# A change to a kernel

A Trainium2 kernel in raw Bass. Each change is traced through the code before it is run; then its result is given, and at the end why.

## The inputs

From the reference program:

~~~python
D_MODEL = 1024
BATCH = 1
SEQ = 256
DEPTH = 2
D_FF = 2816
EPS = 1e-6
NSA_HEADS = 8
NSA_KV_GROUPS = 2
HEAD_DIM = 64
NSA_WIDTH = NSA_HEADS * HEAD_DIM
KV_WIDTH = NSA_KV_GROUPS * HEAD_DIM
CMP_BLOCK = 32
CMP_STRIDE = 16
CMP_HIDDEN = 128
SLC_BLOCK = 64
RATIO = SLC_BLOCK // CMP_STRIDE
SLC_TOP_N = 16
WINDOW = 512
Q_BLOCK = 128
FORCE_BONUS = 1e4
CONV_WIDTH = 512
CONV_K = 3
IN_SIZES = (NSA_WIDTH, 3 * NSA_HEADS, KV_WIDTH, KV_WIDTH, KV_WIDTH, KV_WIDTH,
            KV_WIDTH, KV_WIDTH, CONV_WIDTH, CONV_WIDTH, CONV_WIDTH)
IN_COLS = sum(IN_SIZES)
IN_SPLITS = tuple(int(s) for s in np.cumsum(IN_SIZES)[:-1])
MIX_OUT = NSA_WIDTH + CONV_WIDTH
RWKV_HEAD = 64
RWKV_HEADS = D_MODEL // RWKV_HEAD
DECAY_LORA = 64
AAA_LORA = 64
GATE_LORA = 128
LNX_EPS = 64e-5
DEPTH_2 = 1
MEM_LEN = 256
SSD_HEADS = 16
SSD_HEAD_DIM = 64
SSD_INNER = SSD_HEADS * SSD_HEAD_DIM
SSD_GROUPS = 4
SSD_STATE = 128
SSD_CONV = 4
SSD_CHUNK = 128
ATT_HEADS = 16
ATT_HEAD_DIM = 64
KV_RANK = 256
def setup_inputs(seed=0):
    out = dict(first_inputs(seed))
    for name, value in second_inputs(seed + 1).items():
        if name != "x":
            out[name + "_2"] = value
    for name, value in third_inputs(seed + 2).items():
        if name != "x":
            out[name + "_3"] = value
    return out
def setup_inputs(seed=0):
    import zlib
    import numpy as np
    out = dict(_drawn_inputs(seed))
    spreads = {}
    factors = {'gla_b_gate_3': 3.42, 'gla_norm_3': 35.028, 'kv_norm_3': 23.006, 'swa_sinks_3': 64.0}
    for name, (base, spread) in spreads.items():
        noise = np.random.default_rng([zlib.crc32(name.encode()), seed]).standard_normal(out[name].shape)
        drawn = base * np.exp(spread * noise) if base else spread * noise
        out[name] = __import__('jax').numpy.asarray(drawn.astype(out[name].dtype))
    for name, factor in factors.items():
        out[name] = (out[name] * factor).astype(out[name].dtype)
    return out
~~~

## The kernel

This version passes the check below. Parts that the changes do not touch are left out, as marked.

~~~python
import itertools
from contextlib import ExitStack
import numpy as np
import concourse.bass as bass
from concourse import mybir
P = 128
D = 1024
FF = 2816
NF = FF // P
T1 = 256
T3 = 272
NPAR = 2
# ... lines 13 to 30 left out
COLS, NCOL = table(
# ... lines 32 to 34 left out
    + [(f"ln{i}_{s}_2", 8) for i in range(1, 5) for s in "gb"]
    + [("conv_w_2", 64), ("conv_b_2", 16), ("d_skip_2c", 8), ("ssd_norm_w_2", 8), ("kv_norm_w_2", 2)]
    + [("norm_gains_3", 96), ("kv_norm_3", 8), ("gla_b_gate_3", 4), ("gla_norm_3", 2)])
ROWS, NROW = table([("dt_bias_2", 16), ("a_log_2", 16), ("d_skip_2", 16), ("swa_sinks_3", 16)])
NEAR = 257
CSTS, NCST = table([
    ("ident", 128), ("ones", 128), ("half", 1), ("alibi", 512), ("alibi_cmp", 32), ("m64", 256), ("suf64", 128),
    ("chunk", 2), ("level", 320), ("mask64", 128), ("id64", 64), ("nlow", 64), ("nup", 64), ("tri128", 128), ("suf128", 128), ("swa", 288), ("swab", 128), ("cos", 272), ("sin", 272), ("turn", 128),
    ("reset", 272)])
def constants():
    c = np.zeros((P, NCST), np.float32)
# ... lines 46 to 51 left out
    put("ident", np.eye(P))
# ... lines 53 to 94 left out
def bc(ap, *shape):
    full = list(ap.shape) + list(shape)
    for _ in shape:
# ... lines 98 to 107 left out
class Line:
# ... lines 109 to 135 left out
    def mm(self, o, a, b, first=True, final=True, loose=False):
        return self.e.matmul(o, a, b, start=first, stop=final, skip_group_check=loose)
    def mm3(self, o, a, b, first=True, final=True, loose=False):
        self.mm(o, a[0], b[0], first, False, loose)
        self.mm(o, a[0], b[1], False, False, loose)
        return self.mm(o, a[1], b[0], False, final, loose)
    def tr(self, o, a, ident):
        return self.e.transpose(o, a, ident)
def p3(ap, k):
    return ap.rearrange("p (k t) -> p k t", k=k)
class Weights:
    def __init__(self, K):
        self.K, self.units = K, []
        self.raw, at = K.place("raw", NRAW * UNIT)
        self.lo_ = K.alias("lo", at, NRAW * UNIT)
        self.hi_, _ = K.place("hi", NHI * UNIT, F32R)
# ... lines 152 to 154 left out
        self.his, self.before, self.last = [], [], {}
    def add(self, *aps, spare=None, at=()):
        first, at = len(self.units), list(at)
        for i, ap in enumerate(aps):
            w, key = first + i, self.nring % NHI
# ... lines 160 to 168 left out
        return first
# ... lines 170 to 205 left out
            pe.wait_ge(self.cvp, w // 3 + 1)
        else:
            pe.wait_ge(self.cvl, w - w // 3 + 1)
    def used(self, w):
        return self.done, w + 1
class K:
    def __init__(self, nc, ctx, d, out):
        self.nc, self.ctx, self.d, self.out = nc, ctx, d, out
        self.sems, self.count, self.owns, self.nown = {}, {}, [], 0
        self.mem = self.hybrid = None
        self.at = (nc.sbuf_base + 63) // 64 * 64
        self.W = Weights(self)
        self.par, _ = self.place("par", NPAR * SLOT)
        self.cst, self.cols, self.rows = [self.place(n, w)[0] for n, w in
                                          (("cst", NCST), ("cols", NCOL + P), ("rows", NROW))]
        self.xT = p3(self.place("xT", 8 * T3)[0][:, :], 8)
        h, at = self.place("hT_hi", 8 * T3)
        self.Hf, self.H = p3(h[:, :], 8), p3(self.alias("hh", at, 8 * T3)[:, :], 8)
        l, at = self.place("hT_lo", 8 * T3)
        self.Lf, self.L = p3(l[:, :], 8), p3(self.alias("hl", at, 8 * T3)[:, :], 8)
        self.HL = (self.H, self.L)
        self.yT = p3(self.place("yT", 8 * T3)[0][:, :], 8)
        self.sq_, at = self.place("sq", 8 * T3)
        self.sq, self.sqR = p3(self.sq_[:, :], 8), p3(self.alias("sqr", at, 8 * T3)[:, :], 8)
        self.rstd = p3(self.place("rstd", 3 * T3)[0][:, :], 3)
        self.tmp = p3(self.place("tmp", 4 * T3)[0][:, :], 4)
        self.small, _ = self.place("small", 464)
        self.NA = (nc.sbuf_usable_end - self.at) // 4 // 16 * 16
        self.A, self.Aat = self.place("arena", self.NA)
# ... lines 235 to 240 stand in the diff
        return self.nc.alloc_sbuf_tensor_at(name, [P, n], dt, offset=at), at
    def alias(self, name, at, n, dt=F32R):
        return self.nc.alloc_sbuf_tensor_at(name, [P, n], dt, offset=at)
    def over(self, name, start, k, T):
        return p3(self.alias(name, self.Aat + 4 * start, k * T)[:, :], k)
    def carve(self, start=0):
        pos = self.pos = [start]
        def buf(n, *shape):
            v = self.A[:, pos[0]:pos[0] + n]
            pos[0] += n
# ... lines 251 to 271 left out
    def c(self, name, j=None, w=128):
        at, n = CSTS[name]
        if j is None:
            return self.cst[:, at:at + n]
        return self.cst[:, at + j * w:at + (j + 1) * w]
    def col(self, name, j):
        at = COLS[name][0] + j
        return self.cols[:, at:at + 1]
    def row(self, name):
        at, n = ROWS[name]
        return self.rows[:, at:at + n]
def tiles(T):
    return ((0, 0, P), (1, P, P)) + (((2, T1, T3 - T1),) if T == T3 else ())
class Enter:
    def __init__(self, K):
        self.K = K
# ... lines 288 to 290 left out
    def sp(self, sp):
        K, W = self.K, self.K.W
        W.load(sp, 0, 1)
        sp.e.dma_start(K.cols[:, 0:8], K.d["cols"][:, 0:8]).then_inc(self.cg, 16)
# ... lines 295 to 298 left out
        sp.e.dma_start(K.cst[:, 0:NEAR], K.d["cst"][:, 0:NEAR]).then_inc(self.cl, 16)
        sp.e.dma_start(K.cols[:, 8:], K.d["cols"][:, 8:]).then_inc(self.cl, 16)
# ... lines 301 to 305 left out
    def all(self, e):
        e.wait_ge(*self.gains())
        e.wait_ge(*self.loaded())
    def tables(self, pool):
        K, late = self.K, self.asked
# ... lines 311 to 313 left out
        pool.e.dma_start(K.cst[:, NEAR:NCST], K.d["cst"][:, NEAR:NCST]).then_inc(self.c2, 16)
        pool.e.dma_start(K.rows[:, :], K.d["rows"].broadcast_to([P, NROW])).then_inc(self.c2, 16)
    def have(self, e):
        e.wait_ge(self.c2, 32)
# ... lines 318 to 327 left out
        self.K, self.prev, self.ol = K, prev, K.sem("out")
# ... lines 329 to 343 left out
class Norm:
    def __init__(self, K, T, mult, add, bank, sq=None):
        self.K, self.T, self.mult, self.add, self.bank = K, T, mult, add, bank
        self.sq = K.sq if sq is None else sq
# ... lines 348 to 350 left out
        self.out = K.ps[bank + 1][:, 0:T]
    def sums(self, pe, parts, first=True, final=True):
        K, ps = self.K, self.K.ps[self.bank]
        last = len(parts) - 1
        for i, (k, ready) in enumerate(parts):
            pe.wait_ge(*ready)
            for m, c, n in tiles(self.T):
                t = pe.mm(ps[0:n, m:m + 1], self.sq[:, k, c:c + n], K.ones[:, 0:1], first and i == 0 and m == 0,
                          final and i == last, True)
        if final:
            t.then_inc(self.sum.h, 1)
    def variance(self, dve, over=None, then=None):
        ps = self.K.ps[self.bank]
# ... lines 364 to 381 left out
    def spread(self, pe):
        K = self.K
        pe.wait_ge(*self.rs(0))
        for m, c, n in tiles(self.T):
            t = pe.mm(self.out[:, c:c + n], self.r[0:n, m:m + 1].broadcast_to([n, P]), K.ident[0:n, 0:n])
        t.then_inc(self.spr.h, 1)
class RmsExit:
    BANK = 6
    def __init__(self, K, T, down, gain, j, half, over=None, sq=None):
        self.K, self.T, self.down, self.over = K, T, down, over
        self.sq = K.sq if sq is None else sq
        self.gain = lambda k: K.col(gain, j * 8 + k)
        f = 4.0 if half else 1.0
        self.norm = Norm(K, T, f / D, f * 1e-6, self.BANK, self.sq)
        self.y, self.ysq, self.pr, self.xu = [K.sig(*a) for a in (("y", 8), ("ysq", 8), ("pair", 3), ("xu", 8))]
        down.early = self.early
    def early(self, pe, n):
        if n == 6:
            pe.wait_ge(*self.y(0))
            self.norm.sums(pe, [(0, self.pr(0))], True, False)
# ... lines 402 to 409 stand in the diff
            act.wait_ge(*self.down.bank(n))
            act.act(self.sq[:, n, 0:T], self.down.ps(n)[:, 0:T], ACT.Square).then_inc(self.ysq.h, 1)
            if n in (1, 4):
                self.K.W.hi(act, self.down.upto(4 + n // 4))
    def dve(self, dve):
        K, T = self.K, self.T
        for n in range(8):
            if n == 6:
                self.norm.variance(dve, self.over)
            dve.wait_ge(*self.ysq(n))
            dve.cp(K.yT[:, n, 0:T], self.down.ps(n)[:, 0:T]).then_inc(self.y.h, 1)
            if n in (1, 3, 5):
                k = n - 1
                dve.tt(self.sq[:, k, 0:T], self.sq[:, k, 0:T], self.sq[:, k + 1, 0:T], ALU.add).then_inc(self.pr.h, 1)
# ... lines 424 to 433 left out
        K, T = self.K, self.T
# ... lines 435 to 441 left out
class LayerExit:
    def __init__(self, K, T, down, n, half):
        self.K, self.T, self.down, self.n = K, T, down, n
        self.f = 2.0 if half else 1.0
        self.norm = Norm(K, T, 1.0 / D, self.f * self.f * 1e-5, 6)
        self.y, self.mn, self.yc, self.ysq, self.pr = [
            K.sig(*a) for a in (("y", 8), ("mean", 1), ("yc", 8), ("ysq", 8), ("pair", 3))]
        self.yn, self.xa = K.sig("yn", 8), K.sig("xa", 8)
        self.mean = down.ps(2)
    def means(self, pe):
        K, T = self.K, self.T
        pe.wait_ge(*self.y(2))
        for k in range(8):
            pe.wait_ge(*self.y(k))
            t = pe.mm(self.mean[:, 0:T], K.ones, K.yT[:, k, 0:T], k == 0, k == 7)
        t.then_inc(self.mn.h, 1)
# ... lines 458 to 466 stand in the diff
        for k in range(8):
            act.wait_ge(*self.yc(k))
            act.act(K.sq[:, k, 0:T], K.yT[:, k, 0:T], ACT.Square).then_inc(self.ysq.h, 1)
    def dve(self, dve):
        K, T = self.K, self.T
        for n in range(8):
            dve.wait_ge(*self.down.bank(n))
            dve.stt(K.yT[:, n, 0:T], K.xT[:, n, 0:T], ALPHA * self.f, self.down.ps(n)[:, 0:T],
                    ALU.mult, ALU.add).then_inc(self.y.h, 1)
            if n in (2, 4):
# ... lines 477 to 479 left out
        for k in range(8):
            y = K.yT[:, k, 0:T]
            dve.stt(y, self.mean[:, 0:T], -1.0 / D, y, ALU.mult, ALU.add).then_inc(self.yc.h, 1)
            if k in (3, 5, 7):
                i = k - 3
                dve.wait_ge(*self.ysq(i + 1))
                dve.tt(K.sq[:, i, 0:T], K.sq[:, i, 0:T], K.sq[:, i + 1, 0:T], ALU.add).then_inc(self.pr.h, 1)
# ... lines 487 to 493 left out
        K, T = self.K, self.T
# ... lines 495 to 498 left out
        K, T = self.K, self.T
# ... lines 500 to 504 left out
class Lazy:
    def __init__(self, K, T, prev, gain, j, kept=True, led=False, bank=4):
        self.K, self.T, self.prev, self.led = K, T, prev, led
        self.lead = None
        self.gain = lambda k: K.col(gain, j * 8 + k)
        self.hh, self.hl, self.sq, self.pr = [K.sig(*a) for a in (("hh", 8), ("hl", 8), ("sq", 8), ("pair", 4))]
        if kept:
            self.rs = K.sig("rstd", 1)
        self.norm = Norm(K, T, 1.0 / D, 1e-6, bank)
        self.start = isinstance(prev, Enter)
        self.var, self.after = K.small[:, 0:3], 4e-6
    def act(self, act):
        K, T = self.K, self.T
        if self.start:
            act.wait_ge(*K.enter.gains())
# ... lines 520 to 522 left out
            K.enter.all(act)
# ... lines 524 to 535 left out
    def square(self, act, k):
        act.act(self.K.sq[:, k, 0:self.T], self.K.xT[:, k, 0:self.T], ACT.Square).then_inc(self.sq.h, 1)
    def dve(self, dve):
        K, T = self.K, self.T
        if self.start:
            dve.wait_ge(*K.enter.gains())
# ... lines 542 to 548 left out
        if self.start:
            K.W.lo(dve, 4)
            K.enter.all(dve)
# ... lines 552 to 554 left out
        K, T = self.K, self.T
        dve.stt(K.L[:, k, 0:T], K.xT[:, k, 0:T], self.gain(k), K.H[:, k, 0:T].bitcast(F32),
                ALU.mult, ALU.subtract).then_inc(self.hl.h, 1)
    def variance(self, dve):
        K, T = self.K, self.T
        for k in (0, 2, 4, 6):
            dve.wait_ge(*self.sq(k + 1))
            dve.tt(K.sq[:, k, 0:T], K.sq[:, k, 0:T], K.sq[:, k + 1, 0:T], ALU.add).then_inc(self.pr.h, 1)
        self.norm.variance(dve, then=(self.var, self.after))
# ... lines 564 to 572 left out
        self.K, self.T, self.prev, self.lead = K, T, lead, lead
        self.gain = lambda k: K.col(gain, j * 8 + k)
        self.hh, self.hl, self.rs = [K.sig(*a) for a in (("hh", 8), ("hl", 8), ("rstd", 1))]
        self.norm, self.start = lead.entry.norm, False
# ... lines 577 to 593 left out
        self.K, self.T, self.prev = K, T, prev
        self.hh, self.hl = K.sig("hh", 8), K.sig("hl", 8)
    def act(self, act):
        K, T = self.K, self.T
# ... lines 598 to 604 left out
        K, T = self.K, self.T
# ... lines 606 to 612 left out
            dve.tt(K.L[:, k, 0:T], K.xT[:, k, 0:T], K.H[:, k, 0:T].bitcast(F32),
                   ALU.subtract).then_inc(self.hl.h, 1)
    def pool(self, pool):
        self.prev.upd_pool(pool)
class Full:
    def __init__(self, K, T, prev, gain, j=0, parts=True):
        self.K, self.T, self.prev, self.parts = K, T, prev, parts
        self.gain = lambda k: K.col(gain, j * 8 + k)
        self.sq, self.wh = K.sig("sq", 8), K.sig("whole", 8)
        if parts:
# ... lines 623 to 630 stand in the diff
            self.prev.upd_act(act, k)
            act.wait_ge(*self.prev.x(k))
            act.act(K.sq[:, k, 0:T], K.xT[:, k, 0:T], ACT.Square).then_inc(self.sq.h, 1)
        for k in range(8 * self.parts):
            act.wait_ge(*self.wh(k))
            act.act(K.H[:, k, 0:T], K.sq[:, k, 0:T], ACT.Copy).then_inc(self.hh.h, 1)
    def dve(self, dve):
        K, T = self.K, self.T
        for k in range(8):
            self.prev.upd_dve(dve, k)
        self.norm.variance(dve)
        dve.wait_ge(*self.norm.spr(0))
        for k in range(9):
            if k < 8:
                dve.wait_ge(*self.prev.x(k))
                dve.stt(K.sq[:, k, 0:T], K.xT[:, k, 0:T], self.gain(k), self.norm.out,
                        ALU.mult, ALU.mult).then_inc(self.wh.h, 1)
            if k and self.parts:
                dve.wait_ge(*self.hh(k - 1))
                dve.tt(K.L[:, k - 1, 0:T], K.sq[:, k - 1, 0:T], K.H[:, k - 1, 0:T].bitcast(F32),
# ... lines 651 to 654 left out
class Down:
    BANKS = (6, 7, 0, 1, 2, 3, 4, 5)
    def __init__(self, K, T, name, src, nk, ready, free=None, spare=()):
        self.K, self.T, self.src, self.nk, self.ready, self.free = K, T, src, nk, ready, free
        self.u = K.W.add(*[K.d[name][j] for j in range(nk)], spare=spare, at=range(nk - len(spare), nk))
        self.after = self.u + nk
# ... lines 661 to 668 left out
    def bank(self, n):
        return self.fin(n) if n < 7 else self.K.W.used(self.u + self.nk - 1)
    def pe(self, pe):
        K, T, nk = self.K, self.T, self.nk
# ... lines 673 to 698 left out
class Ffn:
    def __init__(self, K, T, wg, wu, wd, entry, exit_):
        self.K, self.T, self.entry = K, T, entry
# ... lines 702 to 713 left out
    def firsts(self, pe, u, banks):
        K, T = self.K, self.T
        for k in range(8):
            pe.wait_ge(*self.entry.hh(k))
            for i, bank in enumerate(banks):
                K.W.need(pe, u + i)
                hi, lo = K.W.col(u + i, k)
                pe.mm(bank[:, 0:T], hi, K.H[:, k, 0:T], k == 0, False)
                pe.mm(bank[:, 0:T], lo, K.H[:, k, 0:T], False, False)
            pe.wait_ge(*self.entry.hl(k))
            for i, bank in enumerate(banks):
                t = pe.mm(bank[:, 0:T], K.W.col(u + i, k)[0], K.L[:, k, 0:T], False, k == 7)
# ... lines 726 to 728 left out
        K, T = self.K, self.T
# ... lines 730 to 733 left out
    def pe(self, pe):
        K, T = self.K, self.T
# ... lines 736 to 747 left out
        if start:
            K.enter.all(pe)
        if self.lazy and not lead:
            self.entry.norm.sums(pe, [(2 * i, self.entry.pr(i)) for i in range(4)])
# ... lines 752 to 769 left out
        K, T, W, u = self.K, self.T, self.K.W, self.u
# ... lines 771 to 794 left out
        K, T, W, u = self.K, self.T, self.K.W, self.u
# ... lines 796 to 818 left out
    def pool(self, pool):
        K, W, u = self.K, self.K.W, self.u
        self.entry.pool(pool)
        W.lo_pool(pool, u + 8)
        if u == 0:
            K.enter.all(pool)
        if self.lazy:
            self.entry.root(pool)
        for j in range(NF):
            W.lo_pool(pool, u + max(2 * j + 7, 9))
            if j == 2 and u == 0:
                K.enter.tables(pool)
# ... lines 831 to 841 left out
class Param:
    def __init__(self, K, slot, *loads):
        self.K, self.slot, self.loads = K, slot, loads
        self.name = f"par{slot}"
        K.count[self.name] = K.count.get(self.name, 0) + 16 * len(loads)
        self.v = K.count[self.name]
    def view(self, i=0):
        off, w, p0, p1, _ = self.loads[i]
        return self.K.par[p0:p1, self.slot * SLOT + off:self.slot * SLOT + off + w]
    def load(self, pool):
        for i, (_, _, _, _, src) in enumerate(self.loads):
            pool.e.dma_start(self.view(i), src).then_inc(self.K.sem(self.name), 16)
    def have(self):
        return self.K.sem(self.name), self.v
class Mixer:
    def lin(self, pe, u, ps, src, T, ready=None):
# ... lines 858 to 864 left out
    def first(self, pe, u, banks, src, T, high, low):
        W = self.K.W
        for k in range(8):
            pe.wait_ge(*high(k))
            for i, bank in enumerate(banks):
                W.need(pe, u + i)
                for j, w in enumerate(W.col(u + i, k)):
                    pe.mm(bank[:, 0:T], w, src[0][:, k, 0:T], k == j == 0, False)
            pe.wait_ge(*low(k))
            for i, bank in enumerate(banks):
                t = pe.mm(bank[:, 0:T], W.col(u + i, k)[0], src[1][:, k, 0:T], False, k == 7)
                if k == 7:
                    t.then_inc(W.done, 1)
class Nsa(Mixer):
    def __init__(self, K, entry, exit_):
        K.begin()
        self.K, self.entry = K, entry
# ... lines 882 to 886 left out
        self.kp = [buf(2 * T1, 2, T1) for _ in range(2)]
# ... lines 888 to 894 left out
        spare = [K.alias(f"nsas{i}", K.Aat + 4 * (K.pos[0] + UNIT * i), UNIT)[:, :] for i in range(3)]
# ... lines 896 to 910 left out
        self.sc, self.mx, self.ex, self.pr, self.tr, self.pta, self.pv, self.oh, self.ol = [
# ... lines 912 to 917 left out
    def bank(self, j):
        return self.K.ps[j % 4]
    def pe(self, pe):
        K, W, ps, ev = self.K, self.K.W, self.K.ps, self.ev
        src = K.HL
        self.entry.pe(pe)
        self.first(pe, self.u, ps[0:4], src, T1, self.entry.hh, self.entry.hl)
        wg = p3(self.pg.view(), 8)
        pe.wait_ge(*self.pg.have())
        for m in range(2):
            for k in range(8):
                t = pe.mm(ps[4][:, m * 24:m * 24 + 24], K.sq[:, k, m * P:(m + 1) * P], wg[:, k, :], k == 0, k == 7)
        t.then_inc(self.gt.h, 1)
        for j in range(4, 20):
            pe.wait_ge(*ev(j - 4))
            self.lin(pe, self.u + j, self.bank(j), src, T1)
# ... lines 934 to 961 left out
    def hidden(self, pe, s):
        w1 = self.pw[s].view().rearrange("p (j n) -> p j n", j=16)
        pe.wait_ge(*self.pw[s].have())
# ... lines 965 to 970 left out
    def compressed(self, pe, s):
        K = self.K
        w2 = K.cols[:, NCOL:NCOL + P]
# ... lines 974 to 981 left out
        K, m, u = self.K, w // 4, w % 4
# ... lines 983 to 997 left out
        K = self.K
# ... lines 999 to 1008 left out
    def few_turn(self, pe):
        pe.wait_ge(*self.fp(0))
        for i in range(4):
            for h in range(4):
                t = pe.tr(self.few_bank(i)[0:15, h * P:(h + 1) * P], self.S3[:, i // 2, i % 2 * 4 + h, 0:15],
                          self.K.ident)
# ... lines 1015 to 1017 left out
    def turn(self, pe, w):
        K, m, u = self.K, w // 4, w % 4
        pe.wait_ge(*self.pr(w))
# ... lines 1021 to 1024 left out
        for r in range(2):
            h, b = 2 * u + r, K.ps[5 + r]
            for x in range(2):
                for c in range(m + 1):
                    at = (x * (m + 1) + c) * P
                    t = pe.tr(b[:, at:at + P], self.S[:, h, x, c * P:(c + 1) * P], K.ident)
        t.then_inc(self.tr.h, 1)
    def values(self, pe, w):
        K, m, u = self.K, w // 4, w % 4
# ... lines 1034 to 1048 left out
    def act(self, act):
        K, W, ps, ev = self.K, self.K.W, self.K.ps, self.ev
        self.entry.act(act)
        for j in range(22):
            act.wait_ge(*W.used(self.u + j))
            p = self.bank(j)
            if j < 4:
                act.act(self.qT[:, j, :], p[:, 0:T1], ACT.Copy, scale=0.125).then_inc(ev.h(j), 1)
            elif j in (6, 7):
                for i in range(2):
                    rows, k = p[64 * i:64 * i + 64, 0:T1], self.kD[("ks", "kw")[j - 6]]
                    act.act(k[0:64, i, :], rows, ACT.Copy)
                    t = act.act(k[64:128, i, :], rows, ACT.Copy)
# ... lines 1062 to 1120 left out
    def dve(self, dve):
        K, W, ps, ev = self.K, self.K.W, self.K.ps, self.ev
        self.entry.dve(dve)
        K.enter.have(dve)
        dve.mark(dve.e.memset(self.z[:, :, 0:2], 0.0))
        dve.wait_ge(*self.gt(0))
        for j in range(22):
            dve.wait_ge(*W.used(self.u + j))
            p = self.bank(j)
            if j in (4, 5):
                k = self.kp[j - 4]
                for i in range(2):
                    rows = p[64 * i:64 * i + 64, :]
                    dve.cp(k[0:64, i, 0:T1], rows[:, 0:T1])
                    t = dve.cp(k[64:128, i, 0:T1 - 1], rows[:, 1:T1])
# ... lines 1136 to 1168 left out
    def blocks(self, dve, s):
        K = self.K
# ... lines 1171 to 1173 left out
        for x in range(2):
            t = dve.tt(self.E[:, s, 8 * x:8 * x + 8], kv4[:, 0:16:2, :, x:x + 15],
                       bc(K.cols[:, pe_at + 8 * x:pe_at + 8 * x + 8], 2, 15), ALU.add)
        t.then_inc(self.cE.h, 1)
    def keep(self, dve, s):
        K = self.K
# ... lines 1180 to 1188 left out
        K, z, t = self.K, self.z, self.K.tmp[:, c, 0:T1]
# ... lines 1190 to 1207 left out
        K = self.K
# ... lines 1209 to 1234 left out
    def rowmax(self, dve, w):
        K, m, u = self.K, w // 4, w % 4
        nk = P * (m + 1)
        mx, _ = self.st[u]
# ... lines 1239 to 1249 left out
    def probs(self, dve, w):
        m, u = w // 4, w % 4
        nk = P * (m + 1)
        _, den = self.st[u]
# ... lines 1254 to 1264 left out
        t.then_inc(self.pr.h, 1)
    def pool(self, pool):
        W = self.K.W
        pool.wait_ge(*self.K.enter.loaded())
        self.K.enter.tables(pool)
# ... lines 1270 to 1280 left out
class Rwkv(Mixer):
    C0 = float(np.exp(np.float64(-0.5)))
    EVERY, HOPS, NB, NS = 5, 23, 8, 5
    def __init__(self, K, entry, exit_):
        K.begin()
        self.K, self.entry = K, entry
# ... lines 1287 to 1302 left out
        hf, lf, y, sq, tmp = [flat(v) for v in (K.Hf, K.Lf, K.yT, K.sq, K.tmp)]
# ... lines 1304 to 1307 left out
        self.T = [s[:, 1536:2048].rearrange("p (i x c) -> p i x c", i=2, x=4) for s in slots]
        self.ex = [v[:, 0:1024].rearrange("p (i c) -> p i c", i=4) for v in (y, sq)]
        self.vec = [v[:, 1024:2048].rearrange("p (i c) -> p i c", i=4) for v in (y, sq)]
# ... lines 1311 to 1330 left out
        names = ("p0", "ex", "vd", "vp", "t0", "ara", "bkd", "s0", "m4", "l0", "tm", "tt", "gt", "ge", "mv", "y0",
                 "ysq", "yvar", "ypow", "y1", "y2")
# ... lines 1333 to 1339 left out
        spare = [K.alias(f"rws{i}", K.Aat + 4 * (2048 + UNIT * i), UNIT)[:, :] for i in range(3)]
# ... lines 1341 to 1346 left out
    def reg(self, buf, i):
        m, _, cs = self.at(i)
# ... lines 1349 to 1369 left out
    def project(self, pe, n, banks, more=None):
        K, W = self.K, self.K.W
        x = self.xm[n]
        for q in range(8):
# ... lines 1374 to 1384 left out
            if more:
                more(q)
    def projected(self, n, b):
        return self.pd(3 * n + b) if b < 3 else self.K.W.used(self.u + 8 * n + 7)
    def pe(self, pe):
        K, ps = self.K, self.K.ps
# ... lines 1391 to 1393 left out
        pe.wait_ge(*self.p1.have())
# ... lines 1395 to 1403 left out
        pe.wait_ge(*self.p2.have())
# ... lines 1405 to 1424 left out
    def pe_hop(self, pe, i, s):
        K, ps = self.K, self.K.ps
# ... lines 1427 to 1444 left out
        elif s == 1:
            pe.wait_ge(*self.vd(i))
            for x in range(4):
                for u in range(2):
                    at = x % 2 * 256 + u * P
                    t = pe.tr(ps[x // 2][:, at:at + P], self.vec[ln][:, x, u * P:(u + 1) * P], K.ident)
# ... lines 1451 to 1462 left out
        elif s == 3:
# ... lines 1464 to 1469 left out
            if i == 0:
                pe.wait_ge(*self.pg.have())
# ... lines 1472 to 1534 left out
        elif s == 22 and m:
            b = self.Sb(i, 0)
            pe.wait_ge(*self.y2(i))
            for q in range(2):
                for mm in range(2):
                    at = (2 * q + mm) * P
                    t = pe.tr(b[:, at:at + P], self.r[:, mm, (2 * hg + q) * P:(2 * hg + q + 1) * P], K.ident)
# ... lines 1542 to 1610 left out
        K, ps, C0 = self.K, self.K.ps, self.C0
# ... lines 1612 to 1653 left out
    def dve(self, dve):
        K, W, T = self.K, self.K.W, T1
        self.entry.dve(dve)
        K.enter.have(dve)
        h, xx = K.sq, K.yT
# ... lines 1659 to 1691 left out
    def mix_part(self, dve, n):
        K, q = self.K, n % 8
        dve.stt(K.tmp[:, q % 4, 0:T1], K.yT[:, q, 0:T1], K.col("l1_mu", (2, 0, 3)[n // 8] * 8 + q), K.sq[:, q, 0:T1],
# ... lines 1695 to 1698 left out
        K, q = self.K, n % 8
# ... lines 1700 to 1708 left out
    def keys(self, dve):
# ... lines 1710 to 1716 left out
        dve.wait_ge(*self.pk.have())
# ... lines 1718 to 1744 left out
        K, ps = self.K, self.K.ps
        m, hg, cs = self.at(i)
        ln, sl = i % 2, i % self.NS
        T, M4 = self.T[sl], self.M4[sl]
# ... lines 1749 to 1836 left out
    def pool(self, pool):
        W = self.K.W
        pool.wait_ge(*self.K.enter.loaded())
        self.K.enter.tables(pool)
        self.K.enter.have(pool)
# ... lines 1842 to 1858 left out
    def pool_hop(self, pool, i, s):
        K = self.K
# ... lines 1861 to 1863 left out
        if s == 0:
# ... lines 1865 to 1878 left out
            if i < 2:
                pool.turn()
                pool.wait_ge(*self.pg.have())
# ... lines 1882 to 1888 left out
        elif s == 20:
# ... lines 1890 to 1894 left out
            pool.wait_ge(*self.pn.have())
# ... lines 1896 to 1908 left out
class Hybrid(Mixer):
    def __init__(self, K, entry, exit_):
        K.begin()
        K.hybrid = self
        self.K, self.entry = K, entry
        d, sg = K.d, K.own
        self.pt = Param(K, 0, (0, 256, 0, P, d["tokw"]), (256, 512, 0, P, d["kidx"]))
        cols = [("xbc", 16), ("z_2", 8), ("g_ssd", 8), ("ckv", 2), ("qidx", 8)]
        self.u = K.W.add(*[d[n][j] for n, c in cols for j in range(c)])
# ... lines 1918 to 1970 left out
        self.s1, self.mx, self.ex, self.pr, self.tr, self.pta, self.pv, self.oh, self.ol = [
# ... lines 1972 to 1974 left out
        self.mm, self.ma, self.mh, self.ml = [sg("hy_" + x, 8) for x in ("mm", "ma", "mh", "ml")]
        spare = [K.alias(f"hys{i}", K.Aat + 4 * (a3 + 2048 + UNIT * i), UNIT)[:, :] for i in range(3)]
# ... lines 1977 to 1981 left out
    def bank(self, j):
# ... lines 1983 to 1985 left out
    def pe(self, pe):
        K, W, ps, ev = self.K, self.K.W, self.K.ps, self.ev
        self.first(pe, self.u, ps[0:4], K.HL, T1, self.entry.hh, self.entry.hl)
        tw, kw = [p3(self.pt.view(i), 8) for i in range(2)]
        pe.wait_ge(*self.pt.have())
# ... lines 1991 to 1997 left out
        for j in range(4, 42):
            pe.wait_ge(*ev(j - (4 if j < 16 else 2)))
            self.lin(pe, self.u + j, self.bank(j), K.HL, T1)
# ... lines 2001 to 2056 left out
    def cumulate(self, pe):
        K, ps = self.K, self.K.ps
        pe.wait_ge(*self.avd(0))
        K.enter.have(pe)
# ... lines 2061 to 2063 left out
    def turn_x(self, pe, i):
# ... lines 2065 to 2070 left out
        for q in range(4):
            pe.wait_ge(*self.sx(4 * hf + q))
            t = pe.tr(self.K.ps[2 + i][:, q * P:(q + 1) * P], self.xs[:, 4 * hf + q, m * P:(m + 1) * P], self.K.ident)
        t.then_inc(self.xtr.h, 1)
    def turn_b(self, pe):
        pe.wait_ge(*self.t0(0))
        for q in range(4):
            pe.wait_ge(*self.sx(8 + q))
            t = pe.tr(self.K.ps[6][:, q * P:(q + 1) * P], self.BC[:, q, 0:P], self.K.ident)
# ... lines 2080 to 2091 left out
    def group(self, pe, n):
        m, gr = n // 4, n % 4
        tc = slice(m * P, (m + 1) * P)
        G, L, _ = self.gbanks(n)
# ... lines 2096 to 2123 left out
    def y_sums(self, pe):
        K = self.K
        for j in range(8):
            pe.wait_ge(*self.yq(j))
            for m in range(2):
                at = 2 * (j // 2) + m
                t = pe.mm(K.ps[2][:, at:at + 1], K.sq[:, j, m * P:(m + 1) * P], K.ones[:, 0:1],
                          j == 0 and m == 0, j == 7, True)
        t.then_inc(self.ysum.h, 1)
    def y_spread(self, pe):
        K = self.K
        pe.wait_ge(*self.yw(0))
        for b in range(2):
            for x in range(4):
                t = pe.mm(K.ps[3 + b][:, x * P:(x + 1) * P],
                          self.nr[:, 4 * b + x:4 * b + x + 1].broadcast_to([P, P]), K.ident)
            t.then_inc(self.ysp.h, 1)
    def c_sums(self, pe):
        K = self.K
# ... lines 2143 to 2156 left out
        W, ps = self.K.W, self.K.ps
# ... lines 2158 to 2173 left out
        W, ps = self.K.W, self.K.ps
# ... lines 2175 to 2190 left out
        K, m, u = self.K, w // 8, w % 8
# ... lines 2192 to 2200 left out
    def turn(self, pe, w):
        K, m, u = self.K, w // 8, w % 8
        pe.wait_ge(*self.pr(w))
# ... lines 2204 to 2207 left out
        for r in range(2):
            for c in range(m + 1):
                at = (r * (m + 1) + c) * P
                t = pe.tr(K.ps[4 + w % 2][:, at:at + P], self.S[:, w % 4, r, c * P:(c + 1) * P], K.ident)
        t.then_inc(self.tr.h, 1)
    def values(self, pe, w):
        K, m, u = self.K, w // 8, w % 8
# ... lines 2215 to 2225 left out
    def act(self, act):
        K, W, ps, ev = self.K, self.K.W, self.K.ps, self.ev
# ... lines 2228 to 2231 left out
        for j in range(43):
            if j < 42:
                if not 32 <= j < 34:
                    act.wait_ge(*W.used(self.u + j))
                    p = self.bank(j)[:, 0:T1]
# ... lines 2237 to 2255 left out
            if j == 2:
# ... lines 2257 to 2262 left out
                K.enter.have(act)
# ... lines 2264 to 2282 left out
            if 29 < j < 34:
                for q in (2 * (j - 30), 2 * (j - 30) + 1):
                    act.wait_ge(*self.yz(q))
                    act.act(K.sq[:, q, 0:T1], self.yss[:, q, :], ACT.Square).then_inc(self.yq.h, 1)
# ... lines 2287 to 2363 left out
    def dve(self, dve):
        K, W, ps, ev = self.K, self.K.W, self.K.ps, self.ev
        self.entry.dve(dve)
        K.enter.have(dve)
        self.steps(dve)
        dve.mark(dve.e.memset(self.uu[:, :, 0:3], 0.0))
        for j in range(43):
# ... lines 2371 to 2374 left out
            elif 32 <= j < 34:
                dve.wait_ge(*W.used(self.u + j))
                dve.cp(self.cT[:, j - 32, :], self.bank(j)[:, 0:T1]).then_inc(ev.h(j), 1)
# ... lines 2378 to 2456 left out
        for k in range(8):
            dve.wait_ge(*self.dssd.bank(k))
# ... lines 2459 to 2482 left out
        for k in range(9):
            if k < 8:
                dve.wait_ge(*self.datt.bank(k))
# ... lines 2486 to 2503 left out
        K = self.K
# ... lines 2505 to 2518 left out
        K, u, v = self.K, self.uu[:, j % 4, :], self.K.tmp[:, j % 4, 0:T1]
# ... lines 2520 to 2526 left out
    def decay(self, dve, n):
        K, m, gr = self.K, n // 4, n % 4
        G, L, _ = self.gbanks(n)
# ... lines 2530 to 2551 left out
        K = self.K
# ... lines 2553 to 2580 left out
    def rowmax(self, dve, w):
        K, m, u = self.K, w // 8, w % 8
        nk = P * (m + 1)
        mx, _ = self.st[w % 4]
        S = self.S[:, w % 4, :, 0:nk]
# ... lines 2586 to 2595 left out
    def probs(self, dve, w):
        nk = P * (w // 8 + 1)
        _, den = self.st[w % 4]
# ... lines 2599 to 2604 left out
        t.then_inc(self.pr.h, 1)
    def pool(self, pool):
        K, W = self.K, self.K.W
        pool.wait_ge(*K.enter.loaded())
        K.enter.tables(pool)
# ... lines 2610 to 2635 left out
class Mem(Mixer):
    def __init__(self, K, entry, exit_):
        K.begin()
        self.K, self.entry = K, entry
# ... lines 2640 to 2646 left out
        spare = [K.alias(f"mes{i}", K.Aat + 4 * (10240 + UNIT * i), UNIT)[:, :] for i in range(3)]
# ... lines 2648 to 2654 left out
        self.sc, self.mx, self.ex, self.pr, self.tr, self.pta, self.pv, self.oh, self.ol = [
# ... lines 2656 to 2659 left out
    def bank(self, j):
        return self.K.ps[2 + j % 4 if j < 8 else j % 2]
    def pe(self, pe):
        K, W, ps, ev = self.K, self.K.W, self.K.ps, self.ev
# ... lines 2664 to 2709 left out
    def turn(self, pe, w):
        pe.wait_ge(*self.pr(w))
# ... lines 2712 to 2727 left out
        K, W, ps, ev = self.K, self.K.W, self.K.ps, self.ev
# ... lines 2729 to 2763 left out
        K, W, ps = self.K, self.K.W, self.K.ps
# ... lines 2765 to 2794 left out
    def early_act(self, act):
        act.wait_ge(*self.pm.have())
# ... lines 2797 to 2799 left out
    def early_dve(self, dve):
        mem = p3(self.pm.view(), 8)
        dve.wait_ge(*self.pm.have())
# ... lines 2803 to 2806 left out
    def rowmax(self, dve, w):
        mx, _ = self.st[w]
        dve.wait_ge(*self.sc(w))
        dve.redneg(mx, self.K.ps[2 + w % 2][:, 0:T1], ALU.max).then_inc(self.mx.h, 1)
    def probs(self, dve, w):
        _, den = self.st[w]
# ... lines 2813 to 2816 left out
        dve.ts(s, s, den, None, ALU.mult).then_inc(self.pr.h, 1)
    def pool(self, pool):
        K, W = self.K, self.K.W
        pool.wait_ge(*K.enter.loaded())
# ... lines 2821 to 2830 left out
class Enter3:
    def __init__(self, K, prev):
        self.K, self.prev = K, prev
        self.pm = Param(K, 0, (0, P, 0, P, K.d["meta_tokens_3"]))
        self.mc = K.sig("metac", 1)
        K.T = T3
# ... lines 2837 to 2845 left out
    def dve(self, dve):
        K = self.K
        dve.wait_ge(*self.pm.have())
        dve.cp(K.xT[:, :, T1:T3], p3(self.pm.view(), 8)).then_inc(self.mc.h, 1)
    def pool(self, pool):
        pool.wait_ge(*self.K.enter.loaded())
# ... lines 2852 to 2865 left out
class Gla(Mixer):
# ... lines 2867 to 2870 left out
        self.K, self.entry = K, entry
        d, sg, T = K.d, K.own, T3
# ... lines 2873 to 2900 left out
    def pe(self, pe):
        K, ps, ev, T = self.K, self.K.ps, self.ev, T3
# ... lines 2903 to 2905 left out
        pe.wait_ge(*self.pl.have())
# ... lines 2907 to 2939 left out
        K = self.K
# ... lines 2941 to 2948 left out
        K = self.K
# ... lines 2950 to 2990 left out
    def sums(self, pe, h):
        K = self.K
        pe.wait_ge(*self.oq(h))
        pe.wait_ge(*(self.ov(h - 1) if h else self.ac(3)))
        for i in range(2):
            for m, c, n in TILES:
                t = pe.mm(K.ps[2][0:n, 384 + m:385 + m], self.o2[:, i, c:c + n], K.ones[:, 0:1],
                          i == 0 and m == 0, i == 1, True)
        t.then_inc(self.osm.h, 1)
    def spread(self, pe, h):
        K = self.K
# ... lines 3002 to 3008 left out
        K, W, ps, ev, T = self.K, self.K.W, self.K.ps, self.ev, T3
# ... lines 3010 to 3066 left out
    def part(self, act, h):
# ... lines 3068 to 3070 left out
        K, W, ps, ev, T = self.K, self.K.W, self.K.ps, self.ev, T3
# ... lines 3072 to 3168 left out
        K, T = self.K, T3
# ... lines 3170 to 3180 left out
    def pool(self, pool):
        K, W = self.K, self.K.W
        pool.wait_ge(*K.enter.loaded())
# ... lines 3184 to 3205 left out
class Rope:
    def __init__(self, K, n, name, sig):
        self.K = K
        self.qs, self.rm, self.t1, self.t2 = [sig(name + "_" + s, n) for s in ("in", "rot", "cos", "sin")]
    def pe(self, pe, j, src, bank):
        pe.wait_ge(*self.qs(j))
        pe.mm(bank[:, 0:T3], self.K.c("turn"), src).then_inc(self.rm.h, 1)
# ... lines 3213 to 3215 left out
    def dve(self, dve, j, t2, bank, sin):
        dve.wait_ge(*self.rm(j))
        dve.tt(t2, bank[:, 0:T3], sin, ALU.mult).then_inc(self.t2.h, 1)
# ... lines 3219 to 3223 left out
        self.K, self.entry, self.exit = K, entry, self
        T = T3
# ... lines 3226 to 3238 left out
        K, W, T = self.K, self.K.W, T3
# ... lines 3240 to 3258 left out
        K = self.K
# ... lines 3260 to 3276 left out
        K, r = self.K, self.entry.norm.r
# ... lines 3278 to 3287 left out
        K, ps = self.K, self.K.ps
# ... lines 3289 to 3301 left out
        K, W = self.K, self.K.W
# ... lines 3303 to 3322 left out
class Swa(Mixer):
# ... lines 3324 to 3326 left out
        self.K, self.entry = K, entry
        sg, T = K.own, T3
# ... lines 3329 to 3347 left out
        self.sc, self.mx, self.ex, self.pr, self.tr, self.pta, self.pv, self.oh, self.ol = [
            K.sig(x, 16) for x in ("scores", "rowmax", "exps", "probs", "turned", "pta", "pv", "oh", "ol")]
# ... lines 3350 to 3361 left out
        K, ps, T = self.K, self.K.ps, T3
# ... lines 3363 to 3398 left out
        K = self.K
# ... lines 3400 to 3410 left out
        K = self.K
# ... lines 3412 to 3416 left out
        K = self.K
# ... lines 3418 to 3437 left out
    def turn(self, pe, w):
        b = self.K.ps[4]
        pe.wait_ge(*self.pr(w))
# ... lines 3441 to 3472 left out
        K, W, ps, T = self.K, self.K.W, self.K.ps, T3
# ... lines 3474 to 3507 left out
    def query(self, act, j, bank):
# ... lines 3509 to 3511 left out
        act.act(self.qs[:, j % 4, :], bank[:, 0:T3], ACT.Copy, scale=0.125).then_inc(self.rope.qs.h, 1)
# ... lines 3513 to 3521 left out
        K, W, ps, T = self.K, self.K.W, self.K.ps, T3
# ... lines 3523 to 3570 left out
    def rowmax(self, dve, w):
        K, m = self.K, w % 2
        mx, _ = self.st[w]
        S = self.row(w)
# ... lines 3575 to 3585 left out
    def probs(self, dve, w):
        _, den = self.st[w]
# ... lines 3588 to 3591 left out
        dve.tt(s, s, bc(den, 144), ALU.mult).then_inc(self.pr.h, 1)
    def meta_max(self, dve):
        K = self.K
        mx, _, e = self.st2
# ... lines 3596 to 3605 left out
    def meta_probs(self, dve):
        _, den, e = self.st2
# ... lines 3608 to 3616 left out
    def pool(self, pool):
        K, W = self.K, self.K.W
# ... lines 3619 to 3623 left out
        rows = self.S[:, 0:16 * 304].rearrange("p (u m c) -> p m u c", m=2, c=304)
# ... lines 3625 to 3647 left out
    K.enter = made[0]
    K.T = T1
    def exit_of(stage):
        return stage.exit if isinstance(stage, (Ffn, Mixer)) else stage
    def rms(gain, j, half, scaled, sq=None):
# ... lines 3653 to 3687 left out
def program(nc, arrays, stages):
    d = {n: nc.dram_tensor("in_" + n, a.shape, F32, kind="ExternalInput").ap() for n, a in arrays.items()}
    out = nc.dram_tensor("out_0", (D // P, P, T1), F32, kind="ExternalOutput").ap()
    with ExitStack() as ctx:
# ... lines 3692 to 3704 left out
        def _(_):
# ... lines 3706 to 3708 left out
        def _(_):
# ... lines 3710 to 3714 left out
        def _(_):
# ... lines 3716 to 3720 left out
        def _(_):
# ... lines 3722 to 3726 left out
        def _(_):
# ... lines 3728 to 3740 left out
def layout(v):
    d = {"x": tiled(v["x"][0]), "cst": constants(), "meta_tokens_3": tiled(v["meta_tokens_3"])}
    cols = np.zeros((P, NCOL + P), np.float32)
# ... lines 3744 to 3766 left out
    part = lambda i: w[:, c[i]:c[i + 1]]
# ... lines 3768 to 3784 left out
    part = lambda i: w[:, c[i]:c[i + 1]]
# ... lines 3786 to 3817 left out
~~~

## The check

Each version is built for the chip and then run in the instruction-level simulator with its race detector on. The run must end, and the outputs must be finite and agree with the reference within bounds. A version can fail by a data race, a semaphore race, a deadlock, NaN or inf, wrong values, a read of memory that it has not written, or a refusal by the build. The simulator fills memory that was never written with NaN and refuses most reads of bytes that still belong to an earlier tile.

## Change 1, to the kernel above

~~~diff
--- before.py
+++ after.py
@@ -235,6 +235,9 @@
         self.banks = ctx.enter_context(nc.psum_tensor("ps", [P, 8, 512], F32))
         self.ps = [self.banks[:, i, :] for i in range(8)]
         self.ident, self.ones = self.c("ident"), self.c("ones")
+    def hold(self, pe, bank, n):
+        for _ in range(n):
+            pe.mm(self.ps[bank][:, 0:P], self.ident, self.ident)
     def place(self, name, n, dt=F32):
         at = self.at
         self.at += (4 * n + 63) // 64 * 64
@@ -402,8 +405,13 @@
         if n == 7:
             self.norm.sums(pe, [(2, self.pr(1))], False, False)
     def pe(self, pe):
-        self.norm.sums(pe, [(4, self.pr(2)), (6, self.ysq(6)), (7, self.ysq(7))], False, True)
+        K, more = self.K, self.T == T3
+        self.norm.sums(pe, [(4, self.pr(2))], False, False)
+        K.hold(pe, 3, 1)
+        self.norm.sums(pe, [(6, self.ysq(6)), (7, self.ysq(7))], False, True)
+        K.hold(pe, 3, 6 if more else 4)
         self.norm.spread(pe)
+        K.hold(pe, 3, 5)
     def act(self, act):
         K, T = self.K, self.T
         for n in range(8):
@@ -458,9 +466,15 @@
     def squares(self):
         return [(2 * i, self.pr(i)) for i in range(3)] + [(k, self.ysq(k)) for k in (6, 7)]
     def pe(self, pe):
+        K = self.K
         self.means(pe)
-        self.norm.sums(pe, self.squares())
+        K.hold(pe, 3, 7)
+        for part, first, final, n in ((0, True, False, 2), (1, False, False, 2), (2, False, False, 1), (3, False, False, 0),
+                                      (4, False, True, 4)):
+            self.norm.sums(pe, self.squares()[part:part + 1], first, final)
+            K.hold(pe, 3, n)
         self.norm.spread(pe)
+        K.hold(pe, 3, 6)
     def act(self, act):
         K, T = self.K, self.T
         K.W.hi(act, self.down.upto(5))
@@ -623,8 +637,11 @@
             self.hh, self.hl = K.sig("hh", 8), K.sig("hl", 8)
         self.norm = Norm(K, T, 1.0 / D, 1e-6, 4)
     def pe(self, pe):
-        self.norm.sums(pe, [(k, self.sq(k)) for k in range(8)])
+        for k in range(8):
+            self.norm.sums(pe, [(k, self.sq(k))], k == 0, k == 7)
+            self.K.hold(pe, 3, 4 if k == 7 else 2 if self.T == T1 else 1)
         self.norm.spread(pe)
+        self.K.hold(pe, 3, 4)
     def act(self, act):
         K, T = self.K, self.T
         for k in range(8):
~~~

### Trace

1. The hunks, in order.
- Hunk 1 adds `K.hold(pe, bank, n)`: n matmuls `ident` by `ident` into `self.ps[bank][:, 0:P]`, each with start and stop set, with no wait and no increment.
- Hunk 2, `RmsExit.pe`: splits the last `norm.sums` call in two and adds holds on bank 3 (1, then 4 or 6, then 5). The sums use bank 6, the spread bank 7; semaphores `pr`, `ysq`.
- Hunk 3, `LayerExit.pe`: splits `sums` into five calls, with holds on bank 3 after `means`, between the parts and after `spread`. Semaphores `y`, `pr`, `ysq`.
- Hunk 4, `Full.pe`: splits `sums` into eight calls, with holds on bank 3 after each and after `spread`. The sums use bank 4, the spread bank 5; semaphore `sq`.

2. Are the operands of `hold` legal? Both inputs are `self.cst[:, 0:128]`, fp32 in SBUF, 128 by 128. The output is 128 partitions by 128 fp32 columns, 512 bytes of a 2 KiB bank. `spread` already feeds `K.ident` to `pe.mm`. The bytes come from the DMA of `K.cst[:, 0:NEAR]` on `cl`, and `ident` lies in columns 0 to 127, below `NEAR = 257`. The TensorE passes `K.enter.all(pe)` in the first `Ffn.pe` when `start` holds, and the exits follow their stage's down projection. No space is added.

3. Do the split sums keep their flags in `RmsExit`? Before: parts 4, 6, 7 with `first=False, final=True`, so stop fell on part 7 and `sum` rose once. After: the call for part 4 has `final=False` and increments nothing; the call for parts 6 and 7 has `last = 1`, stop on part 7, one increment. The waits `pr(2)`, `ysq(6)`, `ysq(7)` come in the same order. The hold between them starts a group in bank 3. The Trainium skill, "PSUM — Partial Sum Buffer", states that a first matmul clears the written-bits of only the bank that holds its output, so the open group in bank 6 goes on accumulating.

4. The same count for the other two. `LayerExit`: part 0 has `first=True`, with start only at `i == 0 and m == 0`; parts 1 to 3 carry neither flag; part 4 has `final=True`, `last = 0`, one increment. `Full`: k = 0 starts, k = 3 carries neither flag, k = 7 stops and increments `sum`. Both match the earlier single call. The hold count 0 for part 3 is an empty loop.

5. Who else uses bank 3 around `RmsExit.pe`? `BANKS = (6, 7, 0, 1, 2, 3, 4, 5)` has eight entries for outputs n = 0 to 7. The body of `Down.ps` is left out. The printed lines agree with indexing by n: `early` waits `self.y(0)` before it writes bank 6, which is `BANKS[0]`. So bank 3 holds output n = 5, and `LayerExit.mean = down.ps(2)` is bank 0.

6. Are the readers of output 5 finished before the first hold? ScalarE runs `act.act(self.sq[:, n, 0:T], self.down.ps(n)[:, 0:T], ACT.Square)` and increments `ysq`. VectorE waits `ysq(5)`, then `dve.cp(K.yT[:, n, 0:T], self.down.ps(n)[:, 0:T]).then_inc(self.y.h, 1)`. At n = 5 it next issues the `dve.tt` for k = 4 that increments `pr` for the third time (n = 1, 3, 5 give `pr(0)`, `pr(1)`, `pr(2)`). The first hold follows `pe.wait_ge(*self.pr(2))`. The ScalarE read is closed by the chain `ysq(5)`, VectorE wait, `tt`, `pr(2)`. The VectorE copy is the instruction directly ahead of that `tt`; the TensorE does not wait on `y(5)` itself. The same PSUM page states that the VectorE queue is strict FIFO and that an increment attached to an instruction fires at its completion. The copy's reads precede the whole of the `tt` on one in-order pipe. The warning in the Trainium skill, "VectorE: DVE Perf Modes", concerns a consumer on the same engine reading fresh writes; here the hazard is an earlier read against a later TensorE write gated by a later completion. The order rests on `pr(2)`.

7. The later holds of `RmsExit` come after that wait too. Between them VectorE reads outputs 6 and 7 (banks 4 and 5), the sums in bank 6 and `norm.out` in bank 7. None of these is bank 3.

8. `LayerExit`: the reader of bank 3 is `dve.stt(K.yT[:, n, 0:T], ..., self.down.ps(n)[:, 0:T], ...)`, which increments `y`. `means` runs k = 0 to 7 with `pe.wait_ge(*self.y(k))`, so `y(5)` is awaited directly before any hold. The printed `act` reads only `K.yT`. The mean sits in bank 0, the sums in 6, the spread in 7. The holds touch none of them.

9. `Full`: the first hold follows `pe.wait_ge(*self.sq(0))`. `sq(0)` comes from a Square after `act.wait_ge(*self.prev.x(0))`. With an `RmsExit` or `LayerExit` as `prev`, bank 3 was cleared of readers by that exit's own `pe` waits, earlier in the TensorE stream (steps 6 and 8). The bodies of `x`, `upd_act` and `upd_dve` are left out, as is the stage list that picks `prev`; no printed line there reads bank 3.

10. Does a hold destroy data that a following stage needs? `Nsa.pe` calls `self.entry.pe(pe)` and then `self.first(pe, self.u, ps[0:4], ...)`, which writes bank 3 with `k == j == 0` as start. The PSUM page says matmuls start and complete in program order, so the hold's writes land first, and the start at k = 0 overwrites columns 0 to 255. Readers then wait `W.used(self.u + 3)`. `Hybrid.first` and `Ffn.firsts` also open each bank with a start. `y_spread` writes `K.ps[3 + b]` with default start flags. The identity left in columns 0 to 127 is finite and is overwritten before the printed reads. Whether a leading `Lazy` stage fills a bank ahead of an exit's holds is decided in left-out lines.

11. Neighbours and deadlock: each `then_inc` is attached to `t` inside `sums`, `spread` or `means`, before the hold is issued, so no increment moves to a hold matmul. No wait was added or removed, and every semaphore count stays as it was.

12. Weighing: the flags and counts are unchanged, and the new writes go only to bank 3. The riskiest access is the first hold in `RmsExit.pe` against the VectorE copy of output 5; it is closed by `pe.wait_ge(*self.pr(2))`, whose increment sits on the `tt` right behind that copy. A race on bank 3 would be the first fault if that order were not honoured, but the printed lines give it. The forecast is a pass.

Verdict before the run: it passes the check (chance of passing: 76 in 100).

### Result

The version passed the check. It also gave the right result on a Trainium2 chip.

## Why change 1 passed

A near version read memory that it had not written, or went out of bounds:

~~~text
RuntimeError: Attempt to read data for sbuf tensor still_68 (id: 25) accessed memory that's potentially conflicting with
  - cst_53 (line 247, 
~~~

From that version to this one:

~~~diff
--- before.py
+++ after.py
@@ -217,6 +217,6 @@
         self.W = Weights(self)
         self.par, _ = self.place("par", NPAR * SLOT)
-        self.cst, at_cst = self.place("cst", NCST)
-        self.cols, self.rows = [self.place(n, w)[0] for n, w in (("cols", NCOL + P), ("rows", NROW))]
+        self.cst, self.cols, self.rows = [self.place(n, w)[0] for n, w in
+                                          (("cst", NCST), ("cols", NCOL + P), ("rows", NROW))]
         self.xT = p3(self.place("xT", 8 * T3)[0][:, :], 8)
         h, at = self.place("hT_hi", 8 * T3)
@@ -236,10 +236,7 @@
         self.ps = [self.banks[:, i, :] for i in range(8)]
         self.ident, self.ones = self.c("ident"), self.c("ones")
-        self.still = self.alias("still", at_cst, T1)
     def hold(self, pe, bank, n):
-        self.enter.all(pe)
-        self.enter.have(pe)
         for _ in range(n):
-            pe.mm(self.ps[bank][:, 0:T1], self.still[:, 0:P], self.still[:, :])
+            pe.mm(self.ps[bank][:, 0:P], self.ident, self.ident)
     def place(self, name, n, dt=F32):
         at = self.at
@@ -411,9 +408,9 @@
         K, more = self.K, self.T == T3
         self.norm.sums(pe, [(4, self.pr(2))], False, False)
-        K.hold(pe, 3, 3)
+        K.hold(pe, 3, 1)
         self.norm.sums(pe, [(6, self.ysq(6)), (7, self.ysq(7))], False, True)
-        K.hold(pe, 3, 12 if more else 8)
+        K.hold(pe, 3, 6 if more else 4)
         self.norm.spread(pe)
-        K.hold(pe, 3, 10)
+        K.hold(pe, 3, 5)
     def act(self, act):
         K, T = self.K, self.T
@@ -472,11 +469,11 @@
         K = self.K
         self.means(pe)
-        K.hold(pe, 3, 12)
-        for part, first, final, n in ((0, True, False, 3), (1, False, False, 3), (2, False, False, 3), (3, False, False, 0),
-                                      (4, False, True, 7)):
+        K.hold(pe, 3, 7)
+        for part, first, final, n in ((0, True, False, 2), (1, False, False, 2), (2, False, False, 1), (3, False, False, 0),
+                                      (4, False, True, 4)):
             self.norm.sums(pe, self.squares()[part:part + 1], first, final)
             K.hold(pe, 3, n)
         self.norm.spread(pe)
-        K.hold(pe, 3, 12)
+        K.hold(pe, 3, 6)
     def act(self, act):
         K, T = self.K, self.T
@@ -643,7 +640,7 @@
         for k in range(8):
             self.norm.sums(pe, [(k, self.sq(k))], k == 0, k == 7)
-            self.K.hold(pe, 3, 7 if k == 7 else 3 if self.T == T1 else 1)
+            self.K.hold(pe, 3, 4 if k == 7 else 2 if self.T == T1 else 1)
         self.norm.spread(pe)
-        self.K.hold(pe, 3, 7)
+        self.K.hold(pe, 3, 4)
     def act(self, act):
         K, T = self.K, self.T
~~~

The change writes nothing new except bank 3 and reads nothing new except `self.ident`. The operand was the easiest place to break. `self.ident` is `self.c("ident")`, a view of `self.cst`, and the table is loaded under that name by `dma_start(K.cst[:, 0:NEAR], ...)`. Its columns 0 to 127 lie below `NEAR = 257`.

The near version read the same bytes through a second tensor, `self.still = self.alias("still", at_cst, T1)`, of type `F32R` by the default of `alias`. No printed line writes `still`. The message names exactly this pair: a read of `still_68` conflicting with `cst_53`. Its waits `self.enter.all(pe)` and `self.enter.have(pe)` wait for the table loads (the body of `loaded` is left out) but did not help, since the refusal is about ownership, not order.

The rule comes from the message: bytes last written under one tensor may not be read by a matmul like this one under another laid over them. The 256 columns read were loaded constants, so stale data on a chip is unlikely (not run). In the passing kernel the aliases `K.H` and `K.L` are written under their own names, as in `act.act(K.H[:, k, 0:T], ...)`; the writes of the other aliases are not printed.

Bank 3 held too: the holds follow `pr(2)`, `y(5)` or `sq(0)`, and the printed later users open their banks with a start matmul.

The trace in hindsight. Step 2 decided it: it traced the hold's operand to `self.cst` and to the DMA that writes columns below `NEAR` under that name. Steps 6 and 8 closed the bank 3 risk.

Step 5 inferred output 5 in bank 3 with `Down.ps` left out. Steps 9 and 10 rested on left-out bodies and the stage list; step 2 assumed the first `Ffn.pe` precedes every hold. The pass settles these for the check: no race on bank 3 was reported behind `pr(2)`, and no filled bank was spoiled by a hold. The chip run gave the right result.

To carry over. When filler matmuls are added, check that their operands are read under the tensor name that wrote the bytes, since an alias over loaded constants is refused whatever waits precede it. Check also that the last reader of their PSUM bank is behind a wait the TensorE has already passed.
